# A change to a kernel

A Trainium2 kernel in Tile. Each change is traced through the code before it is run; then its result is given, and at the end why.

## The inputs

From the reference program:

~~~python
D_MODEL = 1024
BATCH = 1
SEQ = 512
DEPTH = 1
N_META = 16
HEAD_DIM = 64
SWA_Q_HEADS = D_MODEL // (2 * HEAD_DIM)
SWA_KV_HEADS = max(SWA_Q_HEADS // 4, 1)
SWA_GROUP = SWA_Q_HEADS // SWA_KV_HEADS
FOX_HEADS = D_MODEL // (2 * HEAD_DIM)
SWA_Q_W = SWA_Q_HEADS * HEAD_DIM
SWA_KV_W = SWA_KV_HEADS * HEAD_DIM
FOX_W = FOX_HEADS * HEAD_DIM
D_MIX = SWA_Q_W + FOX_W
OFF_QA = SWA_Q_W
OFF_KA = OFF_QA + SWA_KV_W
OFF_VA = OFF_KA + SWA_KV_W
OFF_QB = OFF_VA + FOX_W
OFF_KB = OFF_QB + FOX_W
OFF_VB = OFF_KB + FOX_W
D_PROJ = OFF_VB + FOX_HEADS
WINDOW = 128
BLOCK = 128
N_BUCKETS = 32
MAX_DISTANCE = 128
D_FF = -(-8 * D_MODEL // (3 * 256)) * 256
EPS = 1e-6
NEG_INF = -1e30
DEPTH_2 = 2
CONF_WIDTH = 512
CONF_KERNEL = 31
SC_WIDTH = 512
SC_KERNEL = 3
MLA_HEADS = 8
QK_NOPE = 64
QK_ROPE = 32
V_HEAD = 64
Q_LORA = 384
KV_LORA = 256
MLA_WIDTH = MLA_HEADS * V_HEAD
ROPE_THETA = 10000.0
Q_BLOCK = 128
N_BRANCH = 3
LN_EPS = 1e-5
RMS_EPS = 1e-6
ADA_SCALE = 0.5
def setup_inputs(seed=0):
    out = dict(first_inputs(seed))
    for name, value in second_inputs(seed + 1).items():
        if name != "x":
            out[name + "_2"] = value
    return out
def setup_inputs(seed=0):
    import zlib
    import numpy as np
    out = dict(_drawn_inputs(seed))
    spreads = {}
    factors = {'sinks': 8.0,
     'b_ada_2': 4.742,
     'conv_a_w_2': 3.335,
     'conv_a_b_2': 8.0,
     'ln_a_g_2': 8.0,
     'ln_a_b_2': 8.0,
     'w_a_out_2': 3.112,
     'q_norm_g_2': 8.0,
     'kv_norm_g_2': 8.0,
     'w_uq_2': 8.0,
     'w_ukv_2': 5.327,
     'w_c_out_2': 5.282}
    for name, (base, spread) in spreads.items():
        noise = np.random.default_rng([zlib.crc32(name.encode()), seed]).standard_normal(out[name].shape)
        drawn = base * np.exp(spread * noise) if base else spread * noise
        out[name] = __import__('jax').numpy.asarray(drawn.astype(out[name].dtype))
    for name, factor in factors.items():
        out[name] = (out[name] * factor).astype(out[name].dtype)
    return out
~~~

## The kernel

This version passes the check below. Parts that the changes do not touch are left out, as marked.

~~~python
from contextlib import ExitStack
import numpy as np
import concourse.bass as bass
import concourse.tile as tile
from concourse import mybir
from concourse._compat import with_exitstack
F32 = mybir.dt.float32
F32R = mybir.dt.float32r
BF16 = mybir.dt.bfloat16
I32 = mybir.dt.int32
AF = mybir.ActivationFunctionType
ALU = mybir.AluOpType
AX = mybir.AxisListType
PSUM = bass.MemoryType.PSUM
DRAM = bass.MemoryType.DRAM
P = 128
D = 1024
S = 512
NM = 16
L = S + NM
NB = S // P
KD = D // P
DFF = 2816
KF = DFF // P
SL = 544
WC = 1040
BIG = 1e30
# ... lines 28 to 33 stand in the diff
        ep = lambda **k: ctx.enter_context(tc.tile_pool(**k))
        self.const = ep(name="const", bufs=1)
        self.wp = ep(name="wp", bufs=3)
        self.rowp = ep(name="rowp", bufs=3)
        self.ap = ep(name="ap", bufs=57)
        self.lp = ep(name="lp", bufs=3)
        self.tp = ep(name="tp", bufs=2)
        self.fp = ep(name="fp", bufs=4)
        self.qp = ep(name="qp", bufs=2)
        self.smp = ep(name="smp", bufs=32)
        self.mmp = ep(name="mmp", bufs=4, space=PSUM)
        self.spp = ep(name="spp", bufs=3, space=PSUM)
        self.pvp = ep(name="pvp", bufs=1, space=PSUM)
        self.dram = ep(name="dram", bufs=1, space=DRAM)
        self.n = 0
        self.bg = []
        self.rate = 0
        self.ahead = AHEAD
# ... lines 52 to 54 left out
    def slab(self, dt=F32, name="a"):
        return self.ap.tile([P, SL], dt, tag="a", name=self.nm(name))
    def tmp(self, dt=F32, name="f"):
        return self.fp.tile([P, SL], dt, tag="f", name=self.nm(name))
    def lrow(self, dt=F32, name="L"):
        return self.lp.tile([P, 2 * SL], dt, tag="L", name=self.nm(name))
    def ptile(self, name="pT"):
        return self.tp.tile([P, 512], F32, tag="pT", name=self.nm(name))
    def quarter(self, name):
        return self.qp.tile([P, P], F32, tag=name, name=self.nm(name))
    def junk(self, n=512):
        return self.qp.tile([P, 512], BF16, tag="junk", name=self.nm("junk"))[:, :n]
    def row(self, name="row"):
        return self.rowp.tile([P, D], F32, tag="row", name=self.nm(name))
    def small(self, n=8, dt=F32, name="sm"):
        return self.smp.tile([P, 8], dt, tag="sm", name=self.nm(name))[:, :n]
    def mm(self, name="mm"):
        return self.mmp.tile([P, 512], F32, tag="mm", name=self.nm(name))
    def sps(self, name="s"):
        return self.spp.tile([P, 512], F32, tag="s", name=self.nm(name))
    def pvs(self, name="pv"):
        return self.pvp.tile([P, 512], F32, tag="pv", name=self.nm(name))
    def cst(self, shape, dt=F32, name="c"):
        return self.const.tile(shape, dt, tag=self.nm(name), name=self.nm(name))
    def mm3(self, ps, w, x, start, stop):
        (wh, wl), (xh, xl) = w, x
        mm = self.nc.tensor.matmul
        mm(ps, lhsT=wh, rhs=xh, start=start, stop=False)
        mm(ps, lhsT=wh, rhs=xl, start=False, stop=False)
        mm(ps, lhsT=wl, rhs=xh, start=False, stop=stop)
    def wload(self, parts, n):
        nc = self.nc
        with self.tc.high_priority(offset=self.ahead):
            raw = self.wp.tile([P, WC], F32, tag="raw", name=self.nm("raw"))
            for dst, src in parts:
                nc.sync.dma_start(dst(raw), src)
            hi = self.wp.tile([P, WC], F32R, tag="hi", name=self.nm("whi"))
            lo = self.wp.tile([P, WC], F32R, tag="lo", name=self.nm("wlo"))
            nc.scalar.copy(hi[:, :n], raw[:, :n])
            nc.vector.tensor_tensor(lo[:, :n], raw[:, :n], hi[:, :n].bitcast(F32), op=ALU.subtract)
        return hi, lo
    def wrows(self, src):
# ... lines 97 to 103 stand in the diff
                h, l = self.slab(F32R, "wrh")[:, :512], self.slab(F32R, "wrl")[:, :512]
                nc.scalar.copy(h, raw[:, sl])
                nc.vector.tensor_tensor(l, raw[:, sl], h.bitcast(F32), op=ALU.subtract)
                hi.append(h)
                lo.append(l)
        return hi, lo
    def wcols(self, w, c0, n, kt=KD):
        hi, lo = self.wload(
            [(lambda r: r[:, :kt * n].rearrange("p (k c) -> p k c", k=kt),
# ... lines 113 to 118 stand in the diff
            nc.scalar.copy(hi, src)
            nc.vector.tensor_tensor(lo, src, hi.bitcast(F32), op=ALU.subtract)
        else:
            nc.scalar.activation(hi, src, AF.Copy, scale=scale)
            nc.vector.scalar_tensor_tensor(lo, src, scale, hi.bitcast(F32), op0=ALU.mult, op1=ALU.subtract)
    def rsqrt(self, v, n):
        nc = self.nc
        ts, stt = nc.vector.tensor_scalar, nc.vector.scalar_tensor_tensor
        q = v.shape[0]
# ... lines 128 to 131 left out
        for _ in range(3):
# ... lines 133 to 145 left out
    def bcast_row(self, dst, src, parts=P, eng=None):
# ... lines 147 to 149 left out
        for _ in range(k):
            if self.bg:
                self.bg.pop(0)()
    def pipeline(self, first, second, fillers, lead=1):
        n, credit, fillers = len(first), 0.0, list(fillers)
        rate = len(fillers) / (n + lead)
        for i in range(n + lead):
            if i < n:
                first[i]()
            if i >= lead:
                second[i - lead]()
            credit += rate
            while credit >= 1.0 and fillers:
                fillers.pop(0)()
                credit -= 1.0
        for f in fillers:
            f()
# ... lines 167 to 177 left out
        self.ident = self.cst([P, P], F32, "ident")
# ... lines 179 to 182 left out
        raw = self.lrow(F32, "vrows")
# ... lines 184 to 194 left out
        self.identb = self.cst([P, P], BF16, "idb")
        self.maskb = self.cst([P, P], BF16, "mkb")
# ... lines 197 to 199 left out
        ps = self.pvs("vps")
# ... lines 201 to 205 left out
    def squares(self, src, a, b, dve=False):
# ... lines 207 to 215 left out
        s2 = self.small(2, F32, "s2")
# ... lines 217 to 220 left out
        hi = [self.slab(F32R, "hnh") for _ in range(KD)]
        lo = [self.slab(F32R, "hnl") for _ in range(KD)]
        self.hn = list(zip(hi, lo))
# ... lines 224 to 246 left out
        ps = self.pvs("mT")
# ... lines 248 to 251 left out
        nc.vector.tensor_tensor(mt, km(ps), self.g_mix.unsqueeze(2).to_broadcast([P, KD, NM]), op=ALU.mult)
# ... lines 253 to 260 left out
        self.hnm = []
        for half in range(2):
# ... lines 263 to 269 left out
    def swa_bias(self):
# ... lines 271 to 285 left out
        quad = lambda a, n, c: bass.AP(Ed.tensor, Ed.offset + a, [[1, P], [L, n], [1, c]])
        Hm = self.quarter("pm")
        nc.sync.dma_start(Hm.rearrange("p (h m) -> p h m", h=8), quad(384, 8, NM))
        pm = self.pvs("Jm")
        nc.tensor.matmul(pm[:, :P], lhsT=self.anti, rhs=Hm, start=True, stop=True)
        self.bias = []
        for g in range(4):
            H = self.slab(F32, "hank")[:, :512]
            nc.sync.dma_start(H.rearrange("p (h k) -> p h k", h=2), quad(2 * g * L, 2, 256))
            ps = self.sps("J")
# ... lines 296 to 302 stand in the diff
                nc.scalar.copy(B[:, 288:416], w[:, P:])
                self.bias.append(B)
    def hnr(self, k, a, b):
        return self.hn[k][0][:, a:b], self.hn[k][1][:, a:b]
    HALVES = ((0, 272), (272, 528))
    def k_half(self, h):
        (a, b), w = self.HALVES[h], self.wk
        for k in range(KD):
            self.mm3(self.kps[h][:, :b - a], (w[0][:, k], w[1][:, k]), self.hnr(k, a, b), k == 0, k == KD - 1)
    def q_load(self, i):
        w_in = self.t["w_in"][0]
# ... lines 314 to 336 left out
        for ps, (a, b) in zip(kps, self.HALVES):
            nc.scalar.copy(kf[:, a:b], ps[:, :b - a])
        self.ka = []
# ... lines 340 to 348 left out
        self.qa = [self.q_out(ps) for ps in qps]
        for i in (2, 3):
            self.qa.append(self.proj_q(*self.q_load(i)))
    def proj_q(self, hi, lo):
        ps = self.mm("q")
        for k in range(KD):
            self.mm3(ps, (hi[:, k], lo[:, k]), self.hnr(k, NM, L), k == 0, k == KD - 1)
        return self.q_out(ps)
    def q_out(self, ps):
        qh, ql = self.slab(F32R, "qh"), self.slab(F32R, "ql")
        self.split(qh[:, :512], ql[:, :512], ps, scale=-0.125)
        return qh, ql
    def proj_v(self):
        nc, t = self.nc, self.t
        w_in = t["w_in"][0]
        self.vb = [self.slab(F32, "vb") for _ in range(NB)]
# ... lines 365 to 375 stand in the diff
                if half == 0:
                    parts = [((lambda r, v=v: v(r)[:, :, :P]), src(640, P)),
                             ((lambda r, v=v: v(r)[:, :, P:324]), src(1792, 196))]
                else:
                    parts = [((lambda r, v=v: v(r)), src(1988, 324))]
# ... lines 381 to 415 stand in the diff
        fv = lambda z: z[:, :40].rearrange("p (b h) -> p b h", b=5)
        bf = self.small(8, F32, "bf")
        self.bcast_row(bf, t["b_forget"][0])
        f, a = fv(self.quarter("pm")), fv(self.quarter("pm"))
        nc.vector.tensor_tensor(f, fl, bf.unsqueeze(1).to_broadcast([P, 5, 8]), op=ALU.add)
        nc.vector.scalar_tensor_tensor(a, f, -1.0, f, op0=ALU.mult, op1=ALU.max)
        nc.scalar.activation(a, a, AF.Exp, scale=-1.0)
        nc.scalar.activation(a, a, AF.Ln, bias=1.0)
        ls = fv(self.quarter("pmT"))
        nc.vector.scalar_tensor_tensor(ls, f, 0.0, a, op0=ALU.min, op1=ALU.subtract)
        self.ls = ls
    def forget_sums(self):
        nc, ls = self.nc, self.ls
        cum = self.slab(F32, "cum")
        ps = self.mm("cumm")
        nc.tensor.matmul(ps[:8, :NM], lhsT=ls[:NM, 4], rhs=self.tri[:NM, :NM], start=True, stop=True)
        nc.vector.tensor_copy(cum[:8, :NM], ps[:8, :NM])
        ps = self.mm("cum")
        for b in range(NB):
            o = ps[:8, b * P:(b + 1) * P]
            nc.tensor.matmul(o, lhsT=ls[:NM, 4], rhs=self.ones[:NM], start=True, stop=False)
            for j in range(b):
# ... lines 438 to 473 stand in the diff
        self.nc.scalar.activation(Lg, Lg, AF.Exp, scale=-1.0, bias=mn, accum_out=den)
    def swa(self, mix, fillers):
        nc = self.nc
        st = {}
        def first(b, half):
            n = 144 if b == 0 else 272
            if half == 0:
                st[b, "pm"] = self.quarter("pm")
            kh, kl = self.ka[b]
            pa = slice(64 * half, 64 * half + 64)
            tk = slice(b * P, (b + 1) * P)
            Lt = self.lrow().rearrange("p (i k) -> p i k", i=4)
            mn = self.small(8, F32, "mn")
            for i in range(4):
                h = i + 4 * half
                qh, ql = self.qa[i]
# ... lines 490 to 493 left out
                bias = self.bias[h][:, 272:416] if b == 0 else self.bias[h][:, :272]
# ... lines 495 to 502 left out
            nc.vector.tensor_tensor(st[b, "pm"].rearrange("p (i h m) -> p i h m", i=4, h=2)[:, :, half], Lt[:, :, :NM],
                                    rd.unsqueeze(2).to_broadcast([P, 4, NM]), op=ALU.mult)
# ... lines 505 to 507 left out
        def second(b, half):
            if half == 0:
                st[b, "pv"] = self.pvs()
            pv, pr = st[b, "pv"], st.pop((b, half))
            npc = 1 if b == 0 else 2
            for j in range(npc):
                tp = self.sps("pT")
                for i in range(4):
                    nc.tensor.transpose(tp[:, i * P:(i + 1) * P], pr[:, i, NM + j * P:NM + (j + 1) * P], self.ident)
                pT = self.ptile()
                nc.scalar.copy(pT, tp)
                vt = b - npc + 1 + j
                nc.tensor.matmul(pv[64 * half:64 * half + 64, :], lhsT=self.va[:, vt * P + 64 * half:vt * P + 64 * half + 64],
                                 rhs=pT, start=(j == 0), stop=False)
            if half == 1:
                self.meta_pv(pv, st.pop((b, "pm")), self.vmA)
                mix[b] = self.mix_split(pv)
        g = [(b, half) for b in range(NB) for half in range(2)]
        self.pipeline([lambda a=a: first(*a) for a in g], [lambda a=a: second(*a) for a in g], fillers)
    def meta_pv(self, pv, pm, vm):
        nc = self.nc
        tp = self.sps("pTm")
        nc.tensor.transpose(tp[:, :P], pm, self.ident)
        pT = self.quarter("pmT")
        nc.scalar.copy(pT, tp[:, :P])
        for i in range(4):
            nc.tensor.matmul(pv[:, i * P:(i + 1) * P], lhsT=vm[:, i * P:(i + 1) * P], rhs=pT, start=False, stop=(i == 3))
    def mix_split(self, pv):
# ... lines 536 to 582 stand in the diff
                for j in range(b + 1):
                    nc.tensor.transpose(tp[:, j * P:(j + 1) * P], Lt[:, half, NM + j * P:NM + (j + 1) * P], self.ident)
                pT.append(self.ptile())
                nc.scalar.copy(pT[half][:, :n], tp[:, :n])
# ... lines 587 to 599 stand in the diff
        def prod(k, b, w):
            xh, xl = acts(k, b)
            for c in range(2):
                o = ps[b][c]
                nc.tensor.matmul(o, lhsT=xh, rhs=w[0][c], start=(k == 0), stop=False)
                nc.tensor.matmul(o, lhsT=xh, rhs=w[1][c], start=False, stop=False)
                nc.tensor.matmul(o, lhsT=xl, rhs=w[0][c], start=False, stop=(k == kt - 1))
        def step(k):
            if k == 0:
                for n, b in enumerate(blocks):
                    ps[b] = (banks[2 * n]("y"), banks[2 * n + 1]("y"))
# ... lines 611 to 613 left out
        def last(b):
# ... lines 615 to 625 left out
        hi, lo = self.wload(parts, D)
        return tuple([z[:, c * 512:(c + 1) * 512] for c in range(2)] for z in (hi, lo))
    def add_rms(self, x, g, p0, p1):
        nc = self.nc
        s2 = self.small(2, F32, "s2")
# ... lines 631 to 635 left out
        for c, p in enumerate((p0, p1)):
            sl = slice(c * 512, (c + 1) * 512)
# ... lines 638 to 640 left out
    def to_feat(self, rows, hi, lo, c0, scale, bank, bias=None):
# ... lines 642 to 644 left out
        for kk in range(0, KD, g):
# ... lines 646 to 650 left out
            for u in range(g):
# ... lines 652 to 655 left out
                if bias is None:
                    nc.scalar.activation(h, src, AF.Identity, scale=s, bias=0.0)
                    todo.append(lambda l=l, src=src, s=s, h=h: nc.vector.scalar_tensor_tensor(
                        l, src, s, h.bitcast(F32), op0=ALU.mult, op1=ALU.subtract))
                else:
                    v = self.tmp(name="uv")[:, :w]
                    nc.vector.tensor_scalar(v, src, s, bias[:, k:k + 1], op0=ALU.mult, op1=ALU.add)
                    nc.scalar.copy(h, v)
                    todo.append(lambda l=l, v=v, h=h: nc.vector.tensor_tensor(l, v, h.bitcast(F32), op=ALU.subtract))
            for f in todo:
                f()
    def first_block(self, finish):
        nc, t = self.nc, self.t
        self.setup()
# ... lines 670 to 682 stand in the diff
        w_out = t["w_out"][0]
# ... lines 684 to 691 stand in the diff
                                    for h in range(2)])
            return self.stream([((lambda r: r[:, :D]), w_out[k * P:(k + 1) * P, :])])
        def post(b, p0, p1):
            h = self.row("h")
            nc.sync.dma_start(h, t["x"][0, b * P:(b + 1) * P, :])
            self.add_rms(h, gpost, p0, p1)
            nc.sync.dma_start(h_d[b * P:(b + 1) * P, :], h)
            ss = self.small(1, F32, "ss")
            self.sumsq(h, ss)
            r = self.rms_cols(ss, 1, D, 1e-6)
            nc.vector.tensor_scalar(h, h, r, None, op0=ALU.mult)
            rows[b] = h
# ... lines 704 to 726 stand in the diff
        act = []
        def prod(w, c0, n, ps):
            wh, wl = w
            for k in range(KD):
                self.mm3(ps[:, c0:c0 + n], (wh[:, k], wl[:, k]), (hh[k][:, c0:c0 + n], hl[k][:, c0:c0 + n]), k == 0, k == KD - 1)
        def fin(pg, pu):
            if len(act) >= KF - 3:
                z = self.lrow(F32R, "fhl")
                a = z[:, :S], z[:, SL:SL + S]
            else:
                a = self.slab(F32R, "fh")[:, :S], self.slab(F32R, "fl")[:, :S]
            s = self.tmp(name="silu")[:, :S]
            nc.scalar.activation(s, pg, AF.Silu)
            nc.vector.tensor_tensor(s, s, pu, op=ALU.mult)
            self.split(*a, s)
# ... lines 742 to 764 stand in the diff
        self.step(len(self.bg))
        self.hn2 = hh = hl = None
        gpost = self.lp_rows(t["ln_post_ffn"][0])
        rows = {}
        def post(b, p0, p1):
            h = self.row("hr")
            nc.sync.dma_start(h, h_d[b * P:(b + 1) * P, :])
            self.add_rms(h, gpost, p0, p1)
            rows[b] = h
        acts = lambda k, b: tuple(z[:, b * P:(b + 1) * P] for z in act[k])
        wrow = lambda k: self.stream([((lambda r: r[:, :D]), wdn[k * P:(k + 1) * P, :])])
        pa = self.tokmm(acts, wrow, KF, (0, 1), post, [self.mm] * 4)
        pb = self.tokmm(acts, wrow, KF, (2, 3), post, [self.sps] * 3 + [self.pvs], tail=3)
        for s in pa:
            s()
        finish((0, 1), rows, self.mm)
        for s in pb[:-2]:
# ... lines 782 to 788 stand in the diff
        g = [self.ptile("bc") for _ in range(2)]
        for c in range(2):
            self.bcast_row(g[c], src[c * 512:(c + 1) * 512])
        return g
    def rope_tables(self):
# ... lines 794 to 798 left out
        ang, k, r = (self.slab(F32, "ang")[:, :S] for _ in range(3))
# ... lines 800 to 802 left out
        c1 = 6.28125
# ... lines 804 to 807 left out
        for dst, turn, off in ((self.cos, 0.25, np.pi / 2), (self.sin, 0.0, 0.0)):
# ... lines 809 to 822 left out
        for src, r0, n, w in ((t["conv_a_w_2"][l], 0, 31, 512), (t["conv_b_w_2"][l], 31, 3, 512),
                              (t["conv_a_b_2"][l:l + 1], 34, 1, 512), (t["ln_a_g_2"][l:l + 1], 35, 1, 512),
                              (t["ln_a_b_2"][l:l + 1], 36, 1, 512), (t["q_norm_g_2"][l:l + 1], 37, 1, 384),
                              (t["kv_norm_g_2"][l:l + 1], 38, 1, 256)):
            nc.sync.dma_start(r[r0:r0 + n, :w], src)
        ps = self.pvs("lc")
# ... lines 829 to 850 left out
        st = {}
# ... lines 852 to 859 left out
        def fin(third):
            acc = st.pop(third)
            if third < 2:
                ps = self.pvs("adac")
                for k in range(KD):
                    nc.tensor.matmul(ps[:, k:k + 1], lhsT=acc[:, k * P:(k + 1) * P], rhs=self.ones[:, 0:1], start=True, stop=True)
                nc.vector.tensor_scalar(cols[:, third], ps[:, :KD], float(third), None, op0=ALU.add)
            else:
                g = self.row("grow")
                for h in range(2):
                    ps = self.pvs("adag")
                    nc.tensor.matmul(ps, lhsT=self.ones, rhs=acc[:, h * 512:(h + 1) * 512], start=True, stop=True)
                    nc.scalar.copy(g[0:1, h * 512:(h + 1) * 512], ps[0:1])
                nc.sync.dma_start(gd, g[0:1, :])
# ... lines 874 to 889 left out
        ps = self.sps("spread")
# ... lines 891 to 893 left out
    def proj(self, w, c0=0, n=S, m=P, ps=None):
        wh, wl = w
        if ps is None:
            ps = self.mm("pj")
        uh, ul = self.u
        o = ps[:m, c0:c0 + n]
        for k in range(KD):
            self.mm3(o, (wh[:, k], wl[:, k]), (uh[k][:, c0:c0 + n], ul[k][:, c0:c0 + n]), k == 0, k == KD - 1)
        self.step(self.rate)
        return ps
    def tanh_half(self, src, name="th"):
        o = self.tmp(name=name)[:, :src.shape[-1]]
        self.nc.scalar.activation(o, src, AF.Tanh, scale=0.5)
        return o
    def lat_load(self, w_in, i):
        if i < 5:
            return self.wcols(w_in, 3584 + i * P, P)
        v = lambda z: z[:, :KD * 96].rearrange("p (k c) -> p k c", k=KD)
# ... lines 912 to 921 stand in the diff
        nc, t = self.nc, self.t
        stt, tt, ts = nc.vector.scalar_tensor_tensor, nc.vector.tensor_tensor, nc.vector.tensor_scalar
        w_in = t["w_in_2"][l]
        lc = self.lcol[l]
        self.rate = 0
        for w, ps in zip(self.lat_w, self.lat):
# ... lines 928 to 935 stand in the diff
            s = self.slab(F32, "lsq")[:, :S]
            nc.scalar.copy(r, lat[i])
            nc.scalar.activation(s, lat[i], AF.Square)
            raw.append(r)
            sq.append(s)
        kh, kl = self.rope(lat[5], self.slab(F32R, "krh"), self.slab(F32R, "krl"))
        lat = None
# ... lines 943 to 963 left out
        ql = kvl = None
        for c in range(4):
            p2 = self.proj(self.wcols(w_in, 512 + c * P, P))
            if c == 0:
                ql, kvl = lat_stats()
                raw, sq = [], []
# ... lines 970 to 990 left out
        K = []
# ... lines 992 to 1068 left out
        fill = []
# ... lines 1070 to 1113 left out
        ps = self.pvs("lm")
# ... lines 1115 to 1129 left out
        ps = self.pvs("lv")
# ... lines 1131 to 1156 left out
        rows = {}
        gb = []
        def post(b, p0, p1):
            xr = self.row("xr")
            nc.sync.dma_start(xr, xd[b * P:(b + 1) * P, :])
            st = self.smp.tile([P, 2, 6], F32, tag="bn", bufs=2, name=self.nm("bn"))
            for c, p in enumerate((p0, p1)):
                sl = slice(c * 512, (c + 1) * 512)
# ... lines 1165 to 1172 left out
            for c in range(2):
                sl = slice(c * 512, (c + 1) * 512)
                stt(xr[:, sl], xr[:, sl], mv[:, 0:1], gb[1][c], op0=ALU.subtract, op1=ALU.mult)
            r = self.rsqrt(v, 1)
            for c in range(2):
                sl = slice(c * 512, (c + 1) * 512)
                stt(xr[:, sl], xr[:, sl], r, gb[2][c], op0=ALU.mult, op1=ALU.add)
            rows[b] = xr
        def wrow(k):
# ... lines 1182 to 1184 left out
        acts = lambda k, b: tuple(z[:, b * P:(b + 1) * P] for z in mh[k])
        p0 = self.tokmm(acts, wrow, KD, (0, 1), post, [self.sps] * 3 + [self.pvs])
        for j in range(KD):
# ... lines 1188 to 1195 left out
            mh.append((hi, lo))
            m[j] = ga[j] = None
            if j:
                p0.pop(0)()
        p0.pop(0)()
        m = ga = af = None
        for src in (self.adav[l][2][0], t["ln_g_2"][l], t["ln_b_2"][l]):
            g = [self.slab(F32, "bc")[:, :512] for _ in range(2)]
            for c in range(2):
                self.bcast_row(g[c], src[c * 512:(c + 1) * 512])
# ... lines 1206 to 1221 stand in the diff
        o = self.slab(F32R, "oh"), self.slab(F32R, "ol")
        for z in o:
            nc.gpsimd.memset(z[:32, :S].bitcast(F32), 0.0)
# ... lines 1225 to 1227 left out
    def rope_sum(self, ps):
        nc = self.nc
        a, b = self.tmp(name="ra"), self.tmp(name="rb")
# ... lines 1231 to 1239 left out
    def mla(self, Q, K, V, cg, oc, fillers):
        nc = self.nc
        st = {}
        def first(i, b):
            n = (b + 1) * P
            tk = slice(b * P, n)
            Lt = self.lrow().rearrange("p (h k) -> p h k", h=2)
            mn = self.small(4, F32, "mn")
# ... lines 1248 to 1263 left out
        def second(i, b):
            n = (b + 1) * P
            tk = slice(b * P, n)
            if b == 0:
                st[i] = self.pvs()
            pv, Lt = st[i], st.pop((i, b))
            pT = []
            for half in range(2):
                tp = self.sps("pT")
# ... lines 1273 to 1281 left out
            if b == NB - 1:
# ... lines 1283 to 1288 left out
                K[i] = None
        u = [(i, b) for i in range(4) for b in range(NB)]
        self.pipeline([lambda a=a: first(*a) for a in u], [lambda a=a: second(*a) for a in u], fillers)
@with_exitstack
def body(ctx, tc, t, out):
    K = Kern(ctx, tc, t, out)
    nc = tc.nc
    K.adav, K.lcol = {}, {}
    xd = [K.dram.tile([S, D], F32, name=f"x_d{l}") for l in range(2)]
    us = {}
# ... lines 1299 to 1305 stand in the diff
                us[l] = [K.slab(F32R, "uh") for _ in range(KD)], [K.slab(F32R, "ul") for _ in range(KD)]
            K.to_feat([rows.pop(b) for b in blocks], *us[l], blocks[0] * P, K.adav[l][1], bank, K.adav[l][0])
        return finish
    def leave(blocks, rows, bank):
        for b in blocks or ():
            nc.sync.dma_start(out[0, b * P:(b + 1) * P, :], rows.pop(b))
    K.first_block(enter(0))
    for l in range(2):
        us[l] = None
        K.layer(l, leave if l else enter(1), xd[l])
def constants():
# ... lines 1317 to 1326 left out
    def bucket(n):
        n = np.maximum(n, 0).astype(np.int32)
        nf = np.maximum(n, 1).astype(np.float32)
        big = 16 + (np.log(nf / np.float32(16)) / np.float32(np.log(128 / 16)) * np.float32(16)).astype(np.int32)
        return np.where(n < 16, n, np.minimum(big, 31))
# ... lines 1332 to 1334 left out
    ok = dm >= 0
    oh[bucket(dm)[ok], 384 + np.arange(144)[ok]] = 1.0
    mbd = (np.arange(512)[None, :] // 64 == i[:, None] // 16).astype(np.float32)
# ... lines 1338 to 1343 stand in the diff
         "conv_a_b_2", "ln_a_g_2", "ln_a_b_2", "w_a_out_2", "conv_b_w_2", "w_b_out_2", "q_norm_g_2", "kv_norm_g_2",
         "w_uq_2", "w_ukv_2", "w_c_out_2", "w_o_2", "ln_g_2", "ln_b_2"]
def kernel(**inputs):
# ... lines 1347 to 1350 left out
    feed = {n: np.ascontiguousarray(inputs[n]) for n in NAMES}
# ... lines 1352 to 1360 left out
~~~

## The check

Each version is built for the chip and then run in the instruction-level simulator with its race detector on. The run must end, and the outputs must be finite and agree with the reference within bounds. A version can fail by a data race, a semaphore race, a deadlock, NaN or inf, wrong values, a read of memory that it has not written, or a refusal by the build. The simulator fills memory that was never written with NaN and refuses most reads of bytes that still belong to an earlier tile. Tile gives a tile its slot at its first write; tiles of one tag take their slots in the order in which the code first writes them, while other ready work may be reordered; a deadlock over slots is found when the kernel is built.

## Change 1, to the kernel above

~~~diff
--- before.py
+++ after.py
@@ -28,6 +28,11 @@
 AHEAD = 100
 RATE_A = 2
 RATE_M = 3
+class Cols:
+    def __init__(self, parts):
+        self.parts = [z.rearrange("p (k c) -> p k c", k=4) for z in parts]
+    def __getitem__(self, key):
+        return self.parts[key[1] // 4][:, key[1] % 4]
 class Kern:
     def __init__(self, ctx, tc, t, out):
         self.tc, self.nc, self.t, self.out = tc, tc.nc, t, out
@@ -97,7 +102,8 @@
         nc = self.nc
         with self.tc.high_priority(offset=self.ahead):
             raw = self.wp.tile([P, WC], F32, tag="raw", name=self.nm("raw"))
-            nc.sync.dma_start(raw[:, :D], src)
+            dst = raw[:, :D]
+            nc.sync.dma_start(dst.rearrange("p (k c) -> p k c", k=KD) if len(src.shape) == 3 else dst, src)
             hi, lo = [], []
             for c in range(2):
                 sl = slice(c * 512, (c + 1) * 512)
@@ -113,6 +119,9 @@
               w[:, c0:c0 + n].rearrange("(k p) c -> p k c", p=P))], kt * n)
         v = lambda z: z[:, :kt * n].rearrange("p (k c) -> p k c", k=kt)
         return v(hi), v(lo)
+    def wkeep(self, w, c0):
+        hi, lo = self.wrows(w[:, c0:c0 + P].rearrange("(k p) c -> p k c", p=P))
+        return Cols(hi), Cols(lo)
     def split(self, hi, lo, src, scale=None):
         nc = self.nc
         if scale is None:
@@ -296,7 +305,9 @@
             nc.tensor.matmul(ps, lhsT=self.anti, rhs=H, start=True, stop=True)
             for h in (2 * g, 2 * g + 1):
                 w = ps[:, (h % 2) * 256:(h % 2 + 1) * 256]
-                B = self.slab(F32, "bias")
+                if h % 2 == 0:
+                    two = self.row("bias") if h < 6 else self.lrow(F32, "bias")
+                B = two[:, (h % 2) * 416:(h % 2) * 416 + 416]
                 nc.vector.tensor_scalar(B[:, :NM], self.ones[:, :NM], r31[:, h:h + 1], -1.0, op0=ALU.mult, op1=ALU.mult)
                 nc.scalar.copy(B[:, NM:272], w)
                 nc.scalar.copy(B[:, 272:288], pm[:, h * NM:(h + 1) * NM])
@@ -365,11 +376,13 @@
         self.va = self.slab(F32, "va")
         self.vmF, self.vmA = self.slab(F32, "vmF"), self.slab(F32, "vmA")
         self.meta_rep()
-        mbd = self.slab(F32, "mbd")
-        nc.sync.dma_start(mbd[:, :512], t["mbd"])
+        mbA, mbF = self.slab(F32, "mbd"), self.slab(F32, "mbd")
+        nc.sync.dma_start(mbA[:, :512], t["mbd"][:, :512])
+        nc.sync.dma_start(mbF[:, :512], t["mbd"][:, 512:])
         fl = self.cst([P, 5, 8], F32, "fl")
-        for half in range(2):
-            ws = []
+        ws = {}
+        def load(half):
+            ws[half] = []
             for k0, kn in ((0, 3), (3, 3), (6, 2)):
                 v = lambda r, kn=kn: r[:, :kn * 324].rearrange("p (k c) -> p k c", k=kn)
                 src = lambda c0, n: w_in[k0 * P:(k0 + kn) * P, c0:c0 + n].rearrange("(k p) c -> p k c", p=P)
@@ -381,35 +394,40 @@
                 hi, lo = self.wload(parts, kn * 324)
                 hv, lv = v(hi), v(lo)
                 for kk in range(kn):
-                    ws.append((hv[:, kk], lv[:, kk]))
-            for tb in range(5):
-                ps = self.mm("v")
-                for k in range(KD):
-                    if tb < 4:
-                        xh, xl = self.hnr(k, NM + tb * P, NM + (tb + 1) * P)
-                    else:
-                        xh, xl = (z[:, (k % 4) * P:(k % 4 + 1) * P] for z in self.hnm[k // 4])
-                    wh, wl = ws[k]
-                    o = ps[:, :324]
-                    nc.tensor.matmul(o, lhsT=xh, rhs=wh, start=(k == 0), stop=False)
-                    nc.tensor.matmul(o, lhsT=xh, rhs=wl, start=False, stop=False)
-                    nc.tensor.matmul(o, lhsT=xl, rhs=wh, start=False, stop=(k == KD - 1))
-                if half == 0:
-                    if tb < 4:
-                        nc.scalar.copy(self.va[:, tb * P:(tb + 1) * P], ps[:, :P])
-                        nc.scalar.copy(self.vb[tb][:, :196], ps[:, P:324])
-                    else:
-                        nc.vector.tensor_tensor(self.vmA[:, :512].rearrange("p (i c) -> p i c", i=4),
-                                                ps[:, :P].unsqueeze(1).to_broadcast([P, 4, P]),
-                                                mbd[:, :512].rearrange("p (i c) -> p i c", i=4), op=ALU.mult)
-                        nc.vector.tensor_tensor(self.vmF[:, :196], ps[:, P:324], mbd[:, :196], op=ALU.mult)
+                    ws[half].append((hv[:, kk], lv[:, kk]))
+        def prod(half, tb):
+            if half not in ws:
+                load(half)
+            ps = self.mm("v")
+            for k in range(KD):
+                if tb < 4:
+                    xh, xl = self.hnr(k, NM + tb * P, NM + (tb + 1) * P)
                 else:
-                    nc.scalar.copy(fl[:, tb], ps[:, 316:324])
-                    if tb < 4:
-                        nc.scalar.copy(self.vb[tb][:, 196:512], ps[:, :316])
-                    else:
-                        nc.vector.tensor_tensor(self.vmF[:, 196:512], ps[:, :316], mbd[:, 196:512], op=ALU.mult)
+                    xh, xl = (z[:, (k % 4) * P:(k % 4 + 1) * P] for z in self.hnm[k // 4])
+                wh, wl = ws[half][k]
+                o = ps[:, :324]
+                nc.tensor.matmul(o, lhsT=xh, rhs=wh, start=(k == 0), stop=False)
+                nc.tensor.matmul(o, lhsT=xh, rhs=wl, start=False, stop=False)
+                nc.tensor.matmul(o, lhsT=xl, rhs=wh, start=False, stop=(k == KD - 1))
+            if half == 0:
+                if tb < 4:
+                    nc.scalar.copy(self.va[:, tb * P:(tb + 1) * P], ps[:, :P])
+                    nc.scalar.copy(self.vb[tb][:, :196], ps[:, P:324])
+                else:
+                    nc.vector.tensor_tensor(self.vmA[:, :512].rearrange("p (i c) -> p i c", i=4),
+                                            ps[:, :P].unsqueeze(1).to_broadcast([P, 4, P]),
+                                            mbA[:, :512].rearrange("p (i c) -> p i c", i=4), op=ALU.mult)
+                    nc.vector.tensor_tensor(self.vmF[:, :196], ps[:, P:324], mbF[:, :196], op=ALU.mult)
+            else:
+                nc.scalar.copy(fl[:, tb], ps[:, 316:324])
+                if tb < 4:
+                    nc.scalar.copy(self.vb[tb][:, 196:512], ps[:, :316])
+                else:
+                    nc.vector.tensor_tensor(self.vmF[:, 196:512], ps[:, :316], mbF[:, 196:512], op=ALU.mult)
         self.fl = fl
+        for tb in range(5):
+            prod(0, tb)
+        return [lambda tb=tb: prod(1, tb) for tb in range(5)]
     def forget(self):
         nc, t = self.nc, self.t
         fl = self.fl
@@ -438,36 +456,37 @@
                 nc.tensor.matmul(o, lhsT=ls[:, j], rhs=self.ones, start=False, stop=False)
             nc.tensor.matmul(o, lhsT=ls[:, b], rhs=self.tri, start=False, stop=True)
         nc.vector.tensor_copy(cum[:8, NM:L], ps[:8])
-        self.cum = cum
-    def forget_rows(self):
-        nc, cum = self.nc, self.cum
-        chi, clo = self.slab(F32R, "chi"), self.slab(F32R, "clo")
-        nc.vector.tensor_copy(chi[:8, :L], cum[:8, :L])
-        nc.vector.tensor_tensor(clo[:8, :L], cum[:8, :L], chi[:8, :L].bitcast(F32), op=ALU.subtract)
-        sel = self.slab(F32R, "sel"), self.slab(F32R, "sel")
-        for i in range(2):
-            nc.vector.tensor_copy(sel[i][:8, :512].rearrange("p (h c) -> p h c", h=4),
-                                  self.ident[:8, 4 * i:4 * i + 4].unsqueeze(2).to_broadcast([8, 4, P]))
-        self.cb = []
-        for h in range(8):
-            c = self.slab(F32, "cb")
-            s = sel[h // 4][:8, (h % 4) * P:(h % 4 + 1) * P]
+        x = self.xcum = self.slab(F32R, "xcum")
+        nc.gpsimd.memset(x[:40, :L].bitcast(F32), 0.0)
+        nc.vector.tensor_copy(x[:8, :L], cum[:8, :L])
+        nc.vector.tensor_tensor(x[32:40, :L], cum[:8, :L], x[:8, :L].bitcast(F32), op=ALU.subtract)
+        self.cb = [None] * 8
+    def forget_rows(self, i):
+        nc = self.nc
+        sel = self.tmp(F32R, "sel")
+        s3 = sel[:, :256].rearrange("p (h c) -> p h c", h=2)
+        nc.gpsimd.memset(sel[:40, :256].bitcast(F32), 0.0)
+        for p0 in (0, 32):
+            nc.gpsimd.tensor_copy(s3[p0:p0 + 8], self.ident[p0:p0 + 8, p0 + 2 * i:p0 + 2 * i + 2].unsqueeze(2).to_broadcast([8, 2, P]))
+        for h in range(2):
+            c = self.cb[2 * i + h] = self.slab(F32, "cb")
             for z in range(2):
                 ps = self.mm("cb")
                 sl = slice(z * 264, (z + 1) * 264)
-                nc.tensor.matmul(ps[:, :264], lhsT=s, rhs=chi[:8, sl], start=True, stop=False)
-                nc.tensor.matmul(ps[:, :264], lhsT=s, rhs=clo[:8, sl], start=False, stop=True)
+                nc.tensor.matmul(ps[:, :264], lhsT=sel[:40, h * P:(h + 1) * P], rhs=self.xcum[:40, sl], start=True, stop=True)
                 nc.scalar.copy(c[:, sl], ps[:, :264])
-            self.cb.append(c)
     def fox_k(self, i):
-        wh, wl = self.wcols(self.t["w_in"][0], 1280 + i * P, P)
-        kh, kl = self.slab(F32R, "kh"), self.slab(F32R, "kl")
-        for a, b in self.HALVES:
+        st = {}
+        def half(a, b):
+            if a == 0:
+                st["w"] = self.wcols(self.t["w_in"][0], 1280 + i * P, P)
+                self.kb.append((self.slab(F32R, "kh"), self.slab(F32R, "kl")))
+            (wh, wl), (kh, kl) = st["w"], self.kb[i]
             ps = self.mm("kb")
             for k in range(KD):
                 self.mm3(ps[:, :b - a], (wh[:, k], wl[:, k]), self.hnr(k, a, b), k == 0, k == KD - 1)
             self.split(kh[:, a:b], kl[:, a:b], ps[:, :b - a])
-        self.kb.append((kh, kl))
+        return [lambda a=a, b=b: half(a, b) for a, b in self.HALVES]
     def fox_q(self, i):
         self.qb.append(self.proj_q(*self.wcols(self.t["w_in"][0], 768 + i * P, P)))
     def probs(self, Lg, mn, den):
@@ -536,47 +555,52 @@
         hi, lo = self.slab(F32R, "mxh"), self.slab(F32R, "mxl")
         self.split(hi[:, :512], lo[:, :512], pv)
         return hi, lo
-    def fox(self, blocks, mix, fillers):
+    def fox(self, mix, fillers):
         nc = self.nc
         st = {}
-        def first(b, i):
+        def first(i, b):
             n = NM + (b + 1) * P
-            if i == 0:
-                st[b, "pm"] = self.quarter("pm")
+            if b == 0:
+                st[i, "pm"] = self.quarter("pm")
             cuts = [(0, n)] if n <= 512 else [(0, 264), (264, n)]
             (qh, ql), (kh, kl) = self.qb[i], self.kb[i]
             tk = slice(b * P, (b + 1) * P)
             Lt = self.lrow().rearrange("p (i k) -> p i k", i=2)
             mn = self.small(8, F32, "mn")
-            for half in range(2):
-                h = 2 * i + half
-                pa = slice(64 * half, 64 * half + 64)
-                Lg = Lt[:, half, :n]
-                for ci, (c0, c1) in enumerate(cuts):
-                    ps = self.sps("s")
-                    o = ps[:, :c1 - c0]
-                    last = ci == len(cuts) - 1
-                    nc.tensor.matmul(o, lhsT=qh[pa, tk], rhs=kh[pa, c0:c1], start=True, stop=False)
-                    nc.tensor.matmul(o, lhsT=qh[pa, tk], rhs=kl[pa, c0:c1], start=False, stop=False)
-                    nc.tensor.matmul(o, lhsT=ql[pa, tk], rhs=kh[pa, c0:c1], start=False, stop=not last)
+            pa = [slice(64 * half, 64 * half + 64) for half in range(2)]
+            for ci, (c0, c1) in enumerate(cuts):
+                last = ci == len(cuts) - 1
+                ps = [self.sps("s") for _ in range(2)]
+                for q, k, end in ((qh, kh, False), (qh, kl, False), (ql, kh, not last)):
+                    for half in range(2):
+                        nc.tensor.matmul(ps[half][:, :c1 - c0], lhsT=q[pa[half], tk], rhs=k[pa[half], c0:c1], start=(q is qh and k is kh), stop=end)
+                for half in range(2):
                     if last:
-                        nc.tensor.matmul(ps[:, c1 - c0 - P:c1 - c0], lhsT=self.identb, rhs=self.maskb, start=False, stop=True)
-                    nc.vector.tensor_tensor_reduce(Lg[:, c0:c1], o, self.cb[h][:, c0:c1], 1.0,
+                        nc.tensor.matmul(ps[half][:, c1 - c0 - P:c1 - c0], lhsT=self.identb, rhs=self.maskb, start=False, stop=True)
+                    nc.vector.tensor_tensor_reduce(Lt[:, half, c0:c1], ps[half][:, :c1 - c0], self.cb[2 * i + half][:, c0:c1], 1.0,
                                                    BIG if ci == 0 else mn[:, 4 + half:5 + half], ALU.add, ALU.min,
                                                    mn[:, half:half + 1] if last else mn[:, 4 + half:5 + half])
-                self.probs(Lg, mn[:, half:half + 1], mn[:, 2 + half:3 + half])
+            for half in range(2):
+                self.probs(Lt[:, half, :n], mn[:, half:half + 1], mn[:, 2 + half:3 + half])
             rd = self.small(2, F32, "rd")
             nc.vector.reciprocal(rd, mn[:, 2:4])
-            nc.vector.tensor_tensor(st[b, "pm"][:, 32 * i:32 * i + 32].rearrange("p (h m) -> p h m", h=2), Lt[:, :, :NM],
+            nc.vector.tensor_tensor(st[i, "pm"][:, 32 * b:32 * b + 32].rearrange("p (h m) -> p h m", h=2), Lt[:, :, :NM],
                                     rd.unsqueeze(2).to_broadcast([P, 2, NM]), op=ALU.mult)
             for half in range(2):
                 nc.vector.tensor_scalar(Lt[:, half, NM:n], Lt[:, half, NM:n], rd[:, half:half + 1], None, op0=ALU.mult)
-            st[b, i] = Lt
-        def second(b, i):
-            if i == 0:
-                st[b, "pv"] = self.pvs()
-            pv, Lt = st[b, "pv"], st.pop((b, i))
+            st[i, b] = Lt
+        def second(i, b):
+            if b == 0:
+                st[i, "pv"] = self.pvs()
+            pv, Lt = st[i, "pv"], st.pop((i, b))
             n = (b + 1) * P
+            tk = slice(b * P, n)
+            if b == NB - 1:
+                tp, pm = self.sps("pTm"), st.pop((i, "pm"))
+                for c in range(NB):
+                    nc.tensor.transpose(tp[:32, c * P:(c + 1) * P], pm[:, 32 * c:32 * c + 32], self.ident)
+                pmT = self.tmp(name="pmT")[:32, :S]
+                nc.scalar.copy(pmT, tp[:32])
             pT = []
             for half in range(2):
                 tp = self.sps("pT")
@@ -587,13 +611,19 @@
             for j in range(b + 1):
                 for half in range(2):
                     h = 2 * i + half
-                    nc.tensor.matmul(pv[64 * half:64 * half + 64, i * P:(i + 1) * P], lhsT=self.vb[j][:, h * 64:(h + 1) * 64],
-                                     rhs=pT[half][:, j * P:(j + 1) * P], start=(i == 0 and j == 0), stop=False)
-            if i == 3:
-                self.meta_pv(pv, st.pop((b, "pm")), self.vmF)
-                mix[b] = self.mix_split(pv)
-        u = [(b, i) for b in blocks for i in range(4)]
-        self.pipeline([lambda a=a: first(*a) for a in u], [lambda a=a: second(*a) for a in u], fillers)
+                    nc.tensor.matmul(pv[64 * half:64 * half + 64, tk], lhsT=self.vb[j][:, h * 64:(h + 1) * 64],
+                                     rhs=pT[half][:, j * P:(j + 1) * P], start=(b == 0), stop=False)
+            if b == NB - 1:
+                nc.tensor.matmul(pv, lhsT=self.vmF[:32, i * P:(i + 1) * P], rhs=pmT, start=False, stop=True)
+                mix.append(self.mix_split(pv))
+        u = [(i, b) for i in range(4) for b in range(NB)]
+        for s in range(len(u) + 1):
+            if s < len(u):
+                first(*u[s])
+            if s:
+                second(*u[s - 1])
+            for f in fillers.get(s, ()):
+                f()
     def tokmm(self, acts, wrow, kt, blocks, post, banks, tail=0):
         nc = self.nc
         ps, ws = {}, []
@@ -670,13 +700,14 @@
         self.start()
         self.proj_swa()
         self.swa_bias()
-        self.proj_v()
-        self.forget()
-        mixA, mixF = {}, {}
+        fill = self.proj_v()
+        mixA, mixF = {}, []
         self.kb, self.qb = [], []
-        k, q = ([lambda i=i, f=f: f(i) for i in range(4)] for f in (self.fox_k, self.fox_q))
-        self.swa(mixA, [k[0], self.forget_sums, k[1], self.forget_rows, k[2], k[3], q[0], q[1], q[2]])
-        self.bias = self.qa = self.ka = None
+        k = [self.fox_k(i) for i in range(4)]
+        q = [lambda i=i: self.fox_q(i) for i in range(4)]
+        r = [lambda i=i: self.forget_rows(i) for i in range(4)]
+        self.swa(mixA, fill + [self.forget, *k[0], self.forget_sums, q[0], r[0], *k[1], q[1]])
+        self.bias = self.qa = self.ka = self.hnm = None
         gpost = self.slab(F32, "gpm"), self.slab(F32, "gpm")
         for c in range(2):
             self.bcast_row(gpost[c][:, :512], t["ln_post_mix"][0, c * 512:(c + 1) * 512])
@@ -684,8 +715,8 @@
         h_d = self.dram.tile([S, D], F32, name="h_d")
         rows = {}
         def acts(k, b):
-            m = mixA[b] if k < 4 else mixF[b]
-            return tuple(z[:, (k % 4) * P:(k % 4 + 1) * P] for z in m)
+            m, c = (mixA[b], k) if k < 4 else (mixF[k - 4], b)
+            return tuple(z[:, c * P:(c + 1) * P] for z in m)
         def wrow(k):
             if k < 4:
                 return self.stream([((lambda r, h=h: r[64 * h:64 * h + 64, :D]), w_out[(k + 4 * h) * 64:(k + 4 * h + 1) * 64, :])
@@ -704,23 +735,19 @@
         def feat(blocks, bank):
             self.to_feat([rows.pop(b) for b in blocks], *self.hn2, blocks[0] * P, self.g_ffn, bank)
         pa = self.tokmm(acts, wrow, KD, (0, 1), post, [self.mm] * 4)
-        p2 = self.tokmm(acts, wrow, KD, (2,), post, [self.mm] * 2)
-        p3 = self.tokmm(acts, wrow, KD, (3,), post, [self.mm] * 2)
-        self.fox((0, 1), mixF, [q[3]] + pa[:4])
-        self.hn = self.hnm = None
-        self.rope_tables()
+        pb = self.tokmm(acts, wrow, KD, (2, 3), post, [self.sps] * 3 + [self.pvs], tail=3)
+        self.fox(mixF, {0: [r[1], k[2][0]], 1: [k[2][1]], 2: [q[2]], 4: [r[2], k[3][0]], 5: [k[3][1]], 6: [q[3]], 7: [r[3]],
+                        8: pa[:1], 9: pa[1:2], 10: pa[2:3], 11: pa[3:4], 13: pa[4:5], 14: pa[5:6], 15: pa[6:7]})
+        self.hn = None
         self.hn2 = [self.slab(F32R, "h2h") for _ in range(KD)], [self.slab(F32R, "h2l") for _ in range(KD)]
-        self.fox((2,), mixF, pa[4:] + [lambda: feat((0, 1), self.mm)] + p2[:4])
-        self.fox((3,), mixF, p2[4:])
-        feat((2,), self.sps)
-        for s in p3[:-1]:
+        for s in pa[7:]:
             s()
+        for s in pb[:3]:
+            s()
+        feat((0, 1), self.mm)
         self.kb = self.qb = self.cb = self.vb = None
-        def rest():
-            p3[-1]()
-            feat((3,), self.mm)
-        self.ffn(h_d, finish, rest)
-    def ffn(self, h_d, finish, second_half):
+        self.ffn(h_d, finish, pb[3:], feat)
+    def ffn(self, h_d, finish, before, feat):
         nc, t = self.nc, self.t
         wgu, wdn = t["w_gate_up"][0], t["w_down"][0]
         hh, hl = self.hn2
@@ -742,23 +769,28 @@
             act.append(a)
         def load(i):
             return self.wcols(wgu, (i % 2) * DFF + (i // 2) * P, P)
-        ws = [load(i) for i in range(3)]
-        pss = [self.sps("gu") for _ in range(3)]
+        ws = [self.wkeep(wgu, (i % 2) * DFF + (i // 2) * P) for i in range(4)]
+        for s in before[:-2]:
+            s()
+        feat((2,), self.sps)
+        before[-2]()
+        pss = [self.mm("gu") for _ in range(4)]
         for w, ps in zip(ws, pss):
             prod(w, 0, 256, ps)
-        second_half()
-        for w, ps in zip(ws, pss):
-            prod(w, 256, 256, ps)
-        fin(pss[0], pss[1])
+        before[-1]()
+        feat((3,), self.sps)
+        for i in range(4):
+            prod(ws[i], 256, 256, pss[i])
+            if i % 2:
+                fin(pss[i - 1], pss[i])
+        self.rope_tables()
         self.c_act()
         for l in range(2):
             self.lcol[l] = self.layer_consts(l)
             self.ada(l)
-        for f in range(1, KF):
-            pg = pss[2] if f == 1 else self.mm("gu")
-            if f > 1:
-                prod(load(2 * f), 0, S, pg)
-            pu = self.mm("gu")
+        for f in range(2, KF):
+            pg, pu = self.mm("gu"), self.mm("gu")
+            prod(load(2 * f), 0, S, pg)
             prod(load(2 * f + 1), 0, S, pu)
             fin(pg, pu)
             self.step(4)
@@ -782,7 +814,7 @@
             s()
         finish((2,), rows, self.mm)
         pb[-2]()
-        finish(None, rows, None)
+        finish(None, rows, ([self.mm] * 4 + [self.sps], self.sps))
         pb[-1]()
         finish((3,), rows, self.sps)
     def lp_rows(self, src):
@@ -912,10 +944,12 @@
         return tuple(v(z) for z in self.wload(
             [((lambda r, i=i: v(r)[:, :, 32 * i:32 * i + 32]),
               w_in[:, 4224:4256].rearrange("(k p) c -> p k c", p=P)) for i in range(3)], KD * 96))
-    def layer_begin(self, l, u):
+    def layer_begin(self, l, u, banks):
         self.u = u
-        self.lat_w = [self.lat_load(self.t["w_in_2"][l], i) for i in range(3)]
-        self.lat = [self.mm("lat") for _ in range(3)]
+        w_in = self.t["w_in_2"][l]
+        self.lat_w = [self.wkeep(w_in, 3584 + i * P) if i < 2 else self.lat_load(w_in, i) for i in range(5)]
+        self.lat = [b("lat") for b in banks[0]]
+        self.lat_bank = banks[1]
         for w, ps in zip(self.lat_w, self.lat):
             self.proj(w, 0, 256, P, ps)
     def layer(self, l, finish, xd):
@@ -928,8 +962,7 @@
             self.proj(w, 256, 256, P, ps)
         lat = self.lat
         self.lat = self.lat_w = None
-        for i in range(3, 6):
-            lat.append(self.proj(self.lat_load(w_in, i), m=96 if i == 5 else P, ps=self.sps("lat")))
+        lat.append(self.proj(self.lat_load(w_in, 5), m=96, ps=self.lat_bank("lat")))
         raw, sq = [], []
         for i in range(5):
             r = self.slab(F32, "latr")[:, :S]
@@ -1206,16 +1239,17 @@
             gb.append(g)
         for s in p0:
             s()
+        pb = self.tokmm(acts, wrow, KD, (2, 3), post, [self.mm] * 4, tail=3)
+        for s in pb[:3]:
+            s()
         finish((0, 1), rows, self.sps)
-        s2, s3 = (self.tokmm(acts, wrow, KD, (b,), post, [self.mm] * 2) for b in (2, 3))
-        for s in s2:
+        for s in pb[3:-2]:
             s()
         finish((2,), rows, self.sps)
-        for s in s3[:-1]:
-            s()
-        finish(None, rows, None)
-        s3[-1]()
-        finish((3,), rows, self.sps)
+        pb[-2]()
+        finish(None, rows, ([self.mm] * 2 + [self.sps] * 3, self.mm))
+        pb[-1]()
+        finish((3,), rows, self.mm)
     def nope(self, ps):
         nc = self.nc
         e = self.slab(F32R, "eh"), self.slab(F32R, "el")
@@ -1299,7 +1333,7 @@
     def enter(l):
         def finish(blocks, rows, bank):
             if blocks is None:
-                return K.layer_begin(l, us[l])
+                return K.layer_begin(l, us[l], bank)
             for b in blocks:
                 nc.sync.dma_start(xd[l][b * P:(b + 1) * P, :], rows[b])
             if blocks[0] == 0:
@@ -1338,6 +1372,8 @@
     rc = np.zeros((P, 2), np.float32)
     rc[:, 0] = (10000.0 ** (-np.arange(0, 32, 2) / 32)).astype(np.float32)[i % 16]
     rc[:, 1] = np.where(i % 32 < 16, -1.0, 1.0)
+    r = np.arange(512)[None, :] // 64
+    mbd = np.concatenate([mbd, (r % 2 == i[:, None] // 16 % 2).astype(np.float32)], 1)
     return {"cmat": cm, "ropec": rc, "onehot": oh, "mbd": mbd}
 NAMES = ["x", "meta_tokens", "rel_bias", "ln_pre_mix", "ln_post_mix", "ln_pre_ffn", "ln_post_ffn", "w_in", "b_forget",
          "sinks", "w_out", "w_gate_up", "w_down", "c_2", "positions_2", "w_ada_2", "b_ada_2", "w_in_2", "conv_a_w_2",
~~~

### Trace

1. Hunks in order.
- `Cols`, `wrows`, `wkeep`: a 128-column weight block is held in four "a" slabs.
- `swa_bias`: bias pairs move to three "row" tiles and one "L" tile.
- `proj_v`: two masks; half 1 becomes five fillers.
- `forget_sums`, `forget_rows(i)`: `xcum` with hi on partitions 0..7 and lo on 32..39; `sel` in tag "f"; one K=40 matmul.
- `fox_k`: split into halves.
- `fox`: order (i, b); two "s" banks; changed `start` flag on `pv`; new meta product.
- `first_block`, `ffn`, `layer_begin`, `layer`, `enter`: new filler schedules and bank lists.
- `constants`: `mbd` grows to 1024 columns.

2. `wkeep`. `raw[:, :D]` is viewed as [p, 8, 128]. Slab c holds k = 4c..4c+3. `Cols[:, 5]` gives `parts[1][:, 1]`, columns 640..767 of raw, which is k=5. The indices agree.

3. Slots in `swa_bias`. h=0,2,4 take three "row" tiles against `rowp` bufs=3, each using 832 of 1024 columns. h=6 takes one "L" slot of 3 and uses 832 of 1088. With lead=1, `first[i]` writes a new `Lt` while `second[i-1]` holds the previous one: two slots plus the bias make 3, which fits. Lines 495 to 507 are left out, so a further "L" tile there is not visible. The next printed `self.row` is in `post`, after `swa`.

4. `proj_v` weights. `load(half)` makes three `wload` calls, 3 "hi" tiles against bufs=3, all read until tb=4. The fill order is prod(1,0..4), `forget`, then `k[0]`. The `wcols` of `k[0][0]` is written after prod(1,4), so its slot frees in program order. `forget` reads `fl` after all five writes of `fl[:, tb]`. `self.hnm = None` comes after `swa`, which runs every filler.

5. `forget_sums` operands. Does `tensor_tensor(x[32:40], cum[:8], x[:8])` break the partition rule? Both inputs start at partition 0, and only the output starts at 32. The Trainium skill, "VectorE: DVE Perf Modes", names the check on the start partitions of the SBUF inputs, and these match. Rows 8..31 are zeroed by the memset of `x[:40, :L]`. For i=1, `ident[0:8, 2:4]` selects rows 2,3 and `ident[32:40, 34:36]` selects rows 34,35, so hi plus lo of heads 2 and 3 are summed. All GpSimd operands are SBUF. One open point: the memsets write float32 views of tiles that a float32r matmul reads. The Trainium skill does not say whether the build accepts this.

6. Names before reads in `fox`. u[s] = (s//4, s%4). first(0,·) needs `qb[0]`, `kb[0]`, `cb[0..1]`, all made in `swa`. first(1,0) at s=4 needs q[1] and k[1] (in `swa`) and r[1] (s=0). first(2,0) at s=8 needs k[2] (s=0,1), q[2] (s=2), r[2] (s=4). first(3,0) at s=12 needs s=4..7. `mixF[0]` is appended at s=4, [1] at s=8, [2] at s=12, [3] at s=16. pa[4] (s=13), pa[5] (s=14) and pa[6] (s=15) read `mixF[0..2]`, and pa[7] follows the loop. Each read has its writer earlier.

7. Score matmuls. The halves sit on row tiles 0 and 64 and write `ps[0]` and `ps[1]`, two live tiles and so two banks. For b=3, n=528, the cuts are (0,264) and (264,528). The second pair of "s" tiles needs one slot from the first pair, which the first cut's reduce releases. No cycle arises.

8. The `pv` accumulation. One bank per i: `if b == 0: st[i, "pv"] = self.pvs()`. The write is `pv[64*half:64*half+64, tk]` with `start=(b == 0)`, inside `for j in range(b + 1)`. Does a start fall twice on one region?
- b=0: j is only 0. Half 0 starts on quadrants 0,1 and half 1 on quadrants 2,3. The Trainium skill, "PSUM — Partial Sum Buffer", states that a first matmul clears the bits of the whole bank on the quadrants it writes, and that different quadrants are independent. After b=0 only columns 0..127 have bits set.
- b=1: columns 128..255, j=0 finds clear bits and overwrites, j=1 adds.
- b=3: columns 384..511, j=0 overwrites, j=1..3 add.
- The last matmul `pv` over 512 columns with `start=False` finds every bit set and adds.
This is the single-start idiom with disjoint columns, and it closes. Both halves use K=128, the same row tile.

9. Meta product. `pm[:, 32*b:32*b+32]` holds (half, meta) for block b. Transposing block c gives `tp[:32, c*P:(c+1)*P]`, rows half*16+m, columns tokens. All 512 columns of `tp[:32]` are written before the copy. The lhsT is `vmF[:32, i*P:(i+1)*P]`, columns of heads 2i and 2i+1. The new mask is `r % 2 == i // 16 % 2` with r = column//64, so row half*16+m keeps the column block with parity half. This needs the meta rows replicated every 16 partitions; `meta_rep` is left out, and the old mask `column//64 == i//16` assumes that layout. The output rows are features 128i.., matching `mixF[k-4]` against `w_out[k*P:(k+1)*P]` and columns b. `mbA` reads `[:, :512]`, the old mask. How the DRAM shape of `mbd` is declared lies in lines 1352 to 1360, left out.

10. PSUM slots in `fox`. "pm" has 2 slots: first(1,0) at s=4 writes the second, second(0,3) frees the first. From s=8, pa[0] holds all four "mm" banks; the last other "mm" user is r[3] at s=7. `second` at b=3 takes three "s" tiles, each freed by its own copy.

11. End of `first_block`. pa[7:] runs `post` for blocks 0,1, which frees "mm" and holds two rows. pb[:3] takes three "s" banks and "pv", after `mix_split`. `feat((0,1), self.mm)` frees both rows. The inside of `tokmm` is left out; the unchanged use `pb[:-2]`, `finish((2,))`, `pb[-2]`, `pb[-1]` shows block 2 posted before the last two steps. Then `feat((2,), self.sps)` has block 2's two "s" banks free, while block 3 holds one "s" and "pv".

12. `ffn`. Four "mm" banks hold gate and up for f=0,1. `prod(w,0,256)` completes over k before `prod(w,256,256)` starts again. That start clears bits only, the finished data stays, and nothing adds to it later. `fin` runs for f=0,1 and then f=2..21, 22 = KF entries.

13. `layer_begin`. In `ffn`, the latents take 4 "mm" plus one "s", block 3 holds "s" and "pv" until `pb[-1]`, and one "s" remains free beside them. The sixth latent then uses "s". In `layer`, block 3 holds two "mm", latents take two "mm" and three "s". `pb[-1]` frees two "mm" for `finish((3,), self.mm)` and the sixth latent. Does `pb[-1]` need a "hi" slot while `lat_load` for i=2,3,4 holds all three? `wrow` lines are left out; `tail=3` and the earlier three `lat_load` calls at the same spot in `ffn` suggest kept weights, but this is not shown for `layer`.

14. Slab count, 57 slots. An upper count around s=7 of `fox`, as if `hn` were still held beside head 3's `cb`: hn 16, vb 4, vmF 1, mixA 8, xcum 1, gpost up to 2, and heads 1..3 with k 6, q 6, cb 6, mixF 2: 52. In `swa` at the end: hn 16, qa 8, ka up to 8, vb 4, va/vmA/vmF 3, mixA 6, k 4, q 4, cb 2, xcum 1, near 56, with `ka` and `hnm` storage left out. In `ffn`, `wkeep` takes 16 beside hn2 16 and mix 12 (blocks 0 and 1 of `mixA` are done), plus gpost 2. The totals are tight and cannot be closed from the printed lines.

15. Weighing. No printed line gives a certain fault. The riskiest new access is the `pv` group, closed by `start=(b == 0)` with one j at b=0. The remaining risks, ranked: a slot deadlock on tag "a" or "hi" (steps 13, 14), then a refusal on the float32r operands (step 5), then precision of values. A pass is forecast, with moderate confidence.

Verdict before the run: it passes the check (chance of passing: 57 in 100).

### Result

The version passed the check.

## Why change 1 passed

A near version failed with a data race:

~~~text
PsumBankConflict: PSUM bank conflict (core 0): PE WRITE(pv_358_1807) and the earlier PE WRITE(pv_358_1807) both use PSUM bank 7, partitions 0-31, and nothing orders them: the earlier instruction is PE instruction #1021 and engine PE is only synchronized with PE instructions through #1005. PSUM collision: two Tensor Engine matmuls from different row tiles (stationary operands at SBUF partitions 0 and 32, tiling mode 32x128) write the same PSUM bank quadrant (partitions 0-127 and 0-127) without ordering. The PE array runs different row tiles of one tiling mode concurrently; on trn2 this is NRT error 1004 (PSUM_COLLISION) at 4 or more fp32 columns per matmul and silently wrong sums at 1-2 colum [cut]
~~~

From that version to this one:

~~~diff
--- before.py
+++ after.py
@@ -597,8 +597,9 @@
             tk = slice(b * P, n)
             if b == NB - 1:
-                tp = self.sps("pTm")
-                nc.tensor.transpose(tp[:, :P], st.pop((i, "pm")), self.ident)
-                pmT = self.quarter("pmT")
-                nc.scalar.copy(pmT, tp[:, :P])
+                tp, pm = self.sps("pTm"), st.pop((i, "pm"))
+                for c in range(NB):
+                    nc.tensor.transpose(tp[:32, c * P:(c + 1) * P], pm[:, 32 * c:32 * c + 32], self.ident)
+                pmT = self.tmp(name="pmT")[:32, :S]
+                nc.scalar.copy(pmT, tp[:32])
             pT = []
             for half in range(2):
@@ -614,7 +615,5 @@
                                      rhs=pT[half][:, j * P:(j + 1) * P], start=(b == 0), stop=False)
             if b == NB - 1:
-                for c in range(NB):
-                    nc.tensor.matmul(pv[:, c * P:(c + 1) * P], lhsT=self.vmF[32 * c:32 * c + 32, i * P:(i + 1) * P],
-                                     rhs=pmT[32 * c:32 * c + 32, :], start=False, stop=(c == NB - 1))
+                nc.tensor.matmul(pv, lhsT=self.vmF[:32, i * P:(i + 1) * P], rhs=pmT, start=False, stop=True)
                 mix.append(self.mix_split(pv))
         u = [(i, b) for i in range(4) for b in range(NB)]
~~~

The weakest place was the meta product that closes the `pv` group in `fox`. The near version ran four matmuls into the one `pv` bank with `lhsT=self.vmF[32 * c:32 * c + 32, ...]`, starting at partitions 0, 32, 64 and 96. The message reports two PE writes of one `pv` tile, stationary operands at partitions 0 and 32, so c=0 and c=1, in bank 7 with nothing ordering them.

The rule comes from the message, and the Trainium skill, "PSUM — Partial Sum Buffer", agrees: TensorE writes from different row tiles of one tiling mode into one bank and quadrant collide. Disjoint columns did not protect c=0 and c=1.

This version transposes each block separately into `tp[:32, c * P:(c + 1) * P]`, so all four blocks sit on partitions 0 to 31, side by side in columns. One instruction, `matmul(pv, lhsT=self.vmF[:32, i * P:(i + 1) * P], rhs=pmT, start=False, stop=True)`, then covers 512 columns from row tile 0, leaving no second row tile to collide with. The other `pv` writers and the four transposes take 128-partition operands from partition 0.

The new score matmuls do use row tiles 0 and 64, and `ps = [self.sps("s") for _ in range(2)]` gives each its own bank. On the chip: not run.

The trace in hindsight. The forecast was right. Steps 7 and 8 hold (separate banks for the score halves, one start per quadrant pair of `pv`), but they did not decide it: the near version has the same score banks and starts and failed. Step 9 checked the meta product's layout but never asked the row-tile question that the near version failed on; step 15 did not list it among the risks.

Step 14's "near 56" adds up as listed: 16+8+8+4+3+6+4+4+2+1 = 56. Its 6 `mixA` slabs leave out block 3, whose two are written in `second(3, 1)`, after `first(3, 1)` has read `qa` and `ka` for the last time, so they do not come on top of those.

Steps 3, 9, 11, 13 and 14 rested on left-out lines. The result settles the slot doubts on "a" and "hi" and the build's acceptance of the float32r memsets, for the build and simulator only.

To carry over. When a change adds matmuls with fewer than 128 contraction rows into a shared PSUM tile, list each one's operand start partition. Unordered writes from different row tiles of one tiling mode into one bank and quadrant collide even on disjoint columns, so give them one row tile, separate PSUM tiles, or a wait or an explicit drain between them.
